# A change to a kernel

A Trainium2 kernel in raw Bass. Each change is traced through the code before it is run; then its result is given, and at the end why.

## The inputs

From the reference program:

~~~python
D_MODEL = 1024
BATCH = 1
SEQ = 1024
DEPTH = 1
GRID_W = 64
CTX_LEN = 256
CHUNK = 64
EPS = 1e-6
NEG_BIG = -1e30
ML_HEADS = 4
ML_QK = D_MODEL // 8
ML_V = D_MODEL // 4
GLA_HEADS = 4
GLA_QK = D_MODEL // 8
GLA_V = D_MODEL // 4
GLA_RANK = 16
GLA_TAU = 16.0
CONV_K = 3
N_GROUPS = 4
EXPERTS_PER_GROUP = 4
N_EXPERTS = N_GROUPS * EXPERTS_PER_GROUP
TOP_K = 2
D_EXPERT = D_MODEL // 2
MOE_BLOCK = 128
ML_QK_W = ML_HEADS * ML_QK
ML_V_W = ML_HEADS * ML_V
GLA_QK_W = GLA_HEADS * GLA_QK
GLA_V_W = GLA_HEADS * GLA_V
IN_SIZES = (ML_QK_W, ML_QK_W, ML_V_W, ML_V_W, 4 * ML_HEADS,
            GLA_QK_W, GLA_QK_W, GLA_V_W, GLA_V_W, 2 * GLA_RANK,
            D_MODEL, D_MODEL)
IN_WIDTH = sum(IN_SIZES)
kernel_name = 'hybrid_mlstm_gla_hmoe_dit'
_drawn_inputs = setup_inputs
def setup_inputs(seed: int = 0) -> dict:
    key = jax.random.key(seed)
    ks = jax.random.split(key, 26)
    def nrm(k, shape, scale):
        return jax.random.normal(k, shape, jnp.float32) * scale
    L = DEPTH
    d = D_MODEL
    inv = d ** -0.5
    gate_offset = jnp.array([0.0, 3.0], jnp.float32)[None, None, :, None]
    return {
        'x': nrm(ks[0], (BATCH, SEQ, d), 1.0),
        'c': nrm(ks[1], (BATCH, d), 1.0),
        'ctx': nrm(ks[2], (BATCH, CTX_LEN, d), 1.0),
        'c_ctx': nrm(ks[3], (d,), 1.0),
        'w_mod': nrm(ks[4], (L, d, 6 * d), 0.5 * inv),
        'b_mod': nrm(ks[5], (L, 6 * d), 0.01),
        'g_norm1': 1.0 + nrm(ks[6], (L, d), 0.1),
        'w_in': nrm(ks[7], (L, d, IN_WIDTH), inv),
        'ml_conv': nrm(ks[8], (L, CONV_K, CONV_K, 2 * ML_QK_W), 1.0 / CONV_K),
        'ml_conv_b': nrm(ks[9], (L, 2 * ML_QK_W), 0.01),
        'b_mgate': (nrm(ks[10], (L, 2, 2, ML_HEADS), 0.1) + gate_offset).reshape(L, 4 * ML_HEADS),
        'ml_norm': 1.0 + nrm(ks[11], (L, ML_V_W), 0.1),
        'gla_w2': nrm(ks[12], (L, 2, GLA_RANK, GLA_QK_W), GLA_RANK ** -0.5),
        'gla_b2': nrm(ks[13], (L, 2, GLA_QK_W), 0.01),
        'gla_norm': 1.0 + nrm(ks[14], (L, GLA_V_W), 0.1),
        'w_proj_m': nrm(ks[15], (L, ML_V_W, d), ML_V_W ** -0.5),
        'w_proj_g': nrm(ks[16], (L, GLA_V_W, d), GLA_V_W ** -0.5),
        'w_out': nrm(ks[17], (L, d, d), inv),
        'g_norm2': 1.0 + nrm(ks[18], (L, d), 0.1),
        'w_grp': nrm(ks[19], (L, d, N_GROUPS), inv),
        'b_grp': nrm(ks[20], (L, N_GROUPS), 0.01),
        'w_rexp': nrm(ks[21], (L, d, N_EXPERTS), inv),
        'b_rexp': nrm(ks[22], (L, N_EXPERTS), 0.01),
        'w_up': nrm(ks[23], (L, N_EXPERTS, d, 2 * D_EXPERT), inv),
        'w_down': nrm(ks[24], (L, N_EXPERTS, D_EXPERT, d), D_EXPERT ** -0.5),
        'g_final': 1.0 + nrm(ks[25], (d,), 0.1),
    }
def setup_inputs(seed=0):
    import zlib
    import numpy as np
    out = dict(_drawn_inputs(seed))
    spreads = {}
    factors = {'ctx': 4.483,
     'c_ctx': 6.714,
     'b_mod': 4.567,
     'ml_conv_b': 23.532,
     'ml_norm': 4.913,
     'gla_w2': 2.827,
     'gla_b2': 27.295,
     'gla_norm': 4.153,
     'b_grp': 36.402,
     'b_rexp': 33.886}
    for name, (base, spread) in spreads.items():
        noise = np.random.default_rng([zlib.crc32(name.encode()), seed]).standard_normal(out[name].shape)
        drawn = base * np.exp(spread * noise) if base else spread * noise
        out[name] = __import__('jax').numpy.asarray(drawn.astype(out[name].dtype))
    for name, factor in factors.items():
        out[name] = (out[name] * factor).astype(out[name].dtype)
    return out
~~~

## The kernel

This version passes the check below. Parts that the changes do not touch are left out, as marked.

~~~python
from contextlib import ExitStack
import concourse.bass as bass
from concourse import mybir
F32 = mybir.dt.float32
F32R = mybir.dt.float32r
I32 = mybir.dt.int32
ALU = mybir.AluOpType
ACT = mybir.ActivationFunctionType
AX = mybir.AxisListType
P = 128
D = 1024
KD = D // P
SEQ = 1024
CTX = 256
T = CTX + SEQ
NT = T // P
NC = CTX // P
NL = SEQ // P
GRID_W = 64
GRID_H = SEQ // GRID_W
HEADS = 4
DK = 128
# ... lines 23 to 26 left out
NEG_BIG = -1e30
# ... lines 28 to 30 left out
EXPERTS = GROUPS * PER_GROUP
# ... lines 32 to 39 left out
COLS = 512
HALF = SEQ // 2
GATE_ROWS = 36
# ... lines 43 to 46 left out
def constants(nc, m, sem, w):
    with ExitStack() as ctx:
        rows = ctx.enter_context(nc.sbuf_tensor("vec_rows", [NVEC, D], F32))
        ps = ctx.enter_context(nc.psum_tensor("vec_ps", [P, KD * NVEC], F32))
# ... lines 51 to 53 left out
        bias_loaded = sem("router_bias_loaded")
        turned = sem("vec_turned")
        moved = sem("vec_moved")
        block = ctx.enter_context(nc.Block())
        @block.sync
        def _(sp):
            loads = [
                (rows[0:9, :], w["ml_conv"][0].rearrange("a b n -> (a b) n")),
                (rows[CONV_B:CONV_B + 1, :], w["ml_conv_b"]),
                (rows[GN1:GN1 + 1, :], w["g_norm1"]),
                (rows[B2:B2 + 1, :], w["gla_b2"].rearrange("a d e -> a (d e)")),
                (rows[NORM_M:NORM_M + 1, :], w["ml_norm"]),
                (rows[NORM_G:NORM_G + 1, :], w["gla_norm"]),
# ... lines 67 to 69 left out
            sp.dma_start(m.router_bias[:, 0:GROUPS], w["b_grp"].partition_broadcast(P)).then_inc(bias_loaded, 16)
            sp.dma_start(m.router_bias[:, GROUPS:], w["b_rexp"].partition_broadcast(P)).then_inc(bias_loaded, 16)
            sp.wait_ge(bias_loaded, 32)
        @block.gpsimd
        def _(pool):
# ... lines 75 to 79 left out
            step(pool.memset(m.ident[:, :], 0.0))
            pool.affine_select(out=m.ident[:, :], in_=m.ident[:, :], compare_op=ALU.not_equal, fill=1.0,
                               base=0, pattern=[[-1, P]], channel_multiplier=1).then_inc(ident_ready, 1)
            step(pool.memset(m.ones[:, :], 1.0))
            step(pool.memset(m.eps[:, :], EPS))
        @block.tensor
        def _(pe):
            pe.wait_ge(ident_ready, 1)
            pe.wait_ge(rows_loaded, 16 * 6)
            for k in range(KD):
                last = pe.transpose(ps[:, k * NVEC:(k + 1) * NVEC], rows[:, k * P:(k + 1) * P],
                                    m.ident[0:NVEC, 0:NVEC])
            last.then_inc(turned, 1)
        @block.vector
        def _(dve):
            dve.wait_ge(turned, 1)
            dve.tensor_copy(m.vec[:, :, :], ps[:, :].rearrange("p (k n) -> p k n", k=KD)).then_inc(moved, 1)
            dve.wait_ge(moved, 1)
def build_masks(m, pool, built):
    n = [0]
    def step(ins):
        n[0] += 1
        ins.then_inc(built, 1)
        pool.wait_ge(built, n[0])
    step(pool.affine_select(out=m.before[:, :], in_=m.ones[:, :], compare_op=ALU.is_gt, fill=0.0,
                            base=0, pattern=[[1, P]], channel_multiplier=-1))
    step(pool.memset(m.row_of[:, :, :], 0.0))
    v = m.row_of[:, :, :].rearrange("p (d h) t -> p d h t", d=2)
    step(pool.affine_select(out=v, in_=v, compare_op=ALU.not_equal, fill=1.0, base=0,
                            pattern=[[-32, 2], [-1, HEADS], [0, P]], channel_multiplier=1))
    step(pool.memset(m.level_mask[:, :, :, :], 1))
    for d in range(2):
        for l in range(LEVELS):
            h = 1 << l
            nj = P // 2 // h
            v = m.level_mask[:, d, l, :].rearrange("p (n j i) -> p n j i", n=HEADS, i=h)
            step(pool.affine_select(out=v, in_=v, compare_op=ALU.is_ge, fill=0.0, base=-h * d,
                                    pattern=[[0, HEADS], [-2 * h, nj], [0, h]], channel_multiplier=1))
            step(pool.affine_select(out=v, in_=v, compare_op=ALU.is_ge, fill=0.0, base=h - 1 + h * d,
                                    pattern=[[0, HEADS], [2 * h, nj], [0, h]], channel_multiplier=-1))
    step(pool.memset(m.restart[:, :, :], 1.0))
    v = m.restart[:, :, :].rearrange("p d (c t) -> p d c t", t=P)
    step(pool.memset(v[:, 0, :, 0:1], 0.0))
    step(pool.memset(v[:, 1, :, P - 1:P], 0.0))
def front(nc, m, sem, w):
# ... lines 125 to 156 stand in the diff
            at = 2 * (n - COLUMN_BLOCKS)
            return [t for t in (at, at + 1) if t < NT]
        @block.sync
# ... lines 160 to 185 stand in the diff
            for j in range(2):
                sp.wait_ge(spread_stored[j], 16 * (NB - COLUMN_BLOCKS) // 2)
        @block.scalar
        def _(act):
            def load_x(t):
                if t >= 2:
                    act.wait_ge(xn_ready, t - 1)
                src = w["ctx"][0, t * P:(t + 1) * P, :] if t < NC else w["x"][0, (t - NC) * P:(t - NC + 1) * P, :]
                act.dma_start(xt[:, t % 2, :], src).then_inc(x_loaded[t % 2], 16)
# ... lines 195 to 212 stand in the diff
                    act.activation(m.mod_col[:, 4 * n:4 * n + 4, :],
                                   out_ps[n % 2][:, 0:8].rearrange("p (c s) -> p c s", s=2), ACT.Copy)\
                        .then_inc(out_moved, 1)
                else:
                    if n - COLUMN_BLOCKS >= 2:
                        act.wait_ge(spread_stored[n % 2], 16 * ((n - COLUMN_BLOCKS) // 2))
                    act.activation(spread[:, n % 2, :], out_ps[n % 2][:, :], ACT.Copy).then_inc(out_moved, 1)
            act.dma_start(c_raw[:, 0, :], w["c"][0].rearrange("(p k) -> p k", k=KD)).then_inc(c_loaded, 16)
            act.dma_start(c_raw[:, 1, :], w["c_ctx"].rearrange("(p k) -> p k", k=KD)).then_inc(c_loaded, 16)
            load_x(0)
            load_x(1)
# ... lines 224 to 241 stand in the diff
                pool.wait_ge(split_hi, t + 1)
                pool.tensor_tensor(h_lo, ht[:, t % 2, :, :], h_hi.bitcast(F32), ALU.subtract).then_inc(split_lo, 1)
# ... lines 244 to 255 stand in the diff
                pe.wait_ge(row_ready, n + 1)
                if n >= 2:
                    pe.wait_ge(out_moved, n - 1)
# ... lines 259 to 268 stand in the diff
                if t >= 2:
                    pe.wait_ge(scaled, t - 1)
                for k in range(KD):
                    last = pe.transpose(x_ps[t % 2][:, k * P:(k + 1) * P], xn[:, t % 2, k * P:(k + 1) * P],
# ... lines 273 to 307 stand in the diff
                                             in1=m.vec[:, :, GN1:GN1 + 1].to_broadcast([P, KD, 2]),
                                             op0=ALU.add, op1=ALU.mult).then_inc(a1_ready, 1)
# ... lines 310 to 315 stand in the diff
    with ExitStack() as ctx:
        sb = lambda n, s, dt=F32: ctx.enter_context(nc.sbuf_tensor(n, s, dt))
        raw = sb("qk_w", [P, 2, KD, P])
        w_hi = sb("qk_w_hi", [P, 2, KD, P], F32R)
        w_lo = sb("qk_w_lo", [P, 2, KD, P], F32R)
        img = sb("qk_img", [P, (GRID_H + 2) * IW])
        line = sb("qk_line", [P, CTX + 2])
        acc, plain = (m.rows_out[:, i, :] for i in range(2))
        bias = sb("small_bias", [GATE_ROWS, 2])
        lr_hi = sb("qk_lr_hi", [64, T], F32R)
        lr_lo = sb("qk_lr_lo", [64, T], F32R)
        lr_placed = sem("qk_lr_placed")
        R = GATE_ROWS
        gate_i, gate_f = sb("gr_gate_i", [R, T]), sb("gr_gate_f", [R, T])
        soft = sb("gr_soft", [R, T])
        mx = sb("gr_max", [R, T])
        b = sb("gr_b", [R, T])
        prev = sb("gr_prev", [R, NT])
        end = sb("gr_end", [R, NT])
        dec = sb("gr_dec", [R, NT])
        rank_raw = m.first_values[0:96, 0:2, :]
        cols = [ctx.enter_context(nc.psum_tensor(f"gr_cols{q}", [P, 512], F32)) for q in range(2)]
        by_chunk = [c[:, 0:NT * R].rearrange("p (c r) -> p c r", r=R) for c in cols]
        dec_cols = cols[1][:, 0:2 * HEADS * NT].rearrange("p (r c) -> p r c", c=NT)
        step, softened, grown, turned, taken, rank_cleared, rank_loaded, rank_split, rows_stored = (
            sem(f"gr_{n}") for n in ("step", "softened", "grown", "turned", "taken", "rank_cleared", "rank_loaded",
                                     "rank_split", "rows_stored"))
        FW, BW = slice(0, HEADS), slice(32, 32 + HEADS)
        chunks = lambda a: a[:, :].rearrange("p (c t) -> p c t", t=P)
        across = lambda a: a[:, :].rearrange("p (c a) -> p c a", a=1).to_broadcast([R, NT, P])
        ps = [ctx.enter_context(nc.psum_tensor(f"qk_ps{j}", [P, 3 * 512], F32)) for j in range(2)]
        w_loaded = [sem(f"qk_w_loaded{j}") for j in range(2)]
        (cleared, bias_loaded, hi_done, lo_done, made, small_left, image, left_g, tap, conv, done) = (
            sem(f"qk_{n}") for n in (
                "cleared", "bias_loaded", "hi_done", "lo_done", "made", "small_left", "image", "left_g", "tap", "conv",
                "done"))
        m_stored, g_stored = m.m_stored, m.g_stored
        block = ctx.enter_context(nc.Block())
# ... lines 354 to 364 left out
        def _(sp):
            def load(s):
                j = s % 2
                if s == 0:
                    sp.wait_ge(cleared, 1)
                    for at, col, n in [(0, GATE, 4), (16, LR, RANK), (32, GATE + 8, 4), (48, LR + RANK, RANK),
                                       (64, GATE + 4, 4), (96, GATE + 12, 4)]:
                        sp.dma_start(raw[:, 0, :, at:at + n], wsrc[:, :, col:col + n]).then_inc(w_loaded[0], 16)
# ... lines 373 to 376 left out
                sp.dma_start(raw[:, j, :, :], wsrc[:, :, col:col + P]).then_inc(w_loaded[j], 16)
# ... lines 378 to 391 left out
            for row, c, at in [(0, 0, 0), (32, 0, 8), (0, 1, 4), (32, 1, 12)]:
                sp.dma_start(bias[row:row + 4, c:c + 1],
                             w["b_mgate"][0, at:at + 4].rearrange("(p a) -> p a", a=1)).then_inc(bias_loaded, 16)
            for s in range(NTILES):
# ... lines 396 to 402 left out
                if s == 12:
                    sp.wait_ge(grown, 4)
                    for q, rows in enumerate((b, gate_f)):
                        for d in range(2):
                            sp.dma_start(m.scan_rows[d, :, q, :, :].rearrange("c h t -> h c t"),
                                         rows[32 * d:32 * d + HEADS, CTX:T].rearrange("h (c t) -> h c t", t=P))\
# ... lines 409 to 415 left out
                if s == NTILES - 5:
                    sp.wait_ge(rank_split, 2)
                    for q in range(4):
                        k = slice(q * KD // 4, (q + 1) * KD // 4)
                        sp.dma_start(m.first_values[:, k, :], wsrc[:, k, VM:VM + COLS]).then_inc(m.first_loaded, 16)
# ... lines 421 to 429 left out
        def _(pool):
            pool.memset(raw[:, 0, :, :], 0.0).then_inc(cleared, 1)
            pool.wait_ge(cleared, 1)
            pool.memset(bias[:, :], 0.0).then_inc(cleared, 1)
# ... lines 434 to 438 left out
        def _(pe):
            def turn(q, src):
                for c in range(NT):
                    last = pe.transpose(by_chunk[q][:, c, :], src[:, c * P:(c + 1) * P], m.ident[0:R, 0:R])
                return last
            for s in range(NTILES):
                j = s % 2
                if s == 11:
                    pe.wait_ge(grown, 4)
                    turn(0, gate_i)
                    turn(1, soft).then_inc(turned, 1)
                if s == 13:
# ... lines 451 to 454 left out
                    last.then_inc(turned, 1)
# ... lines 456 to 462 left out
                for at, t0, n in parts(s):
                    out = ps[j][:, at:at + n]
                    for k in range(KD):
                        h_hi, h_lo = (h[:, k, :] for h in m.tokens(t0, n))
                        pe.matmul(out, w_hi[:, j, k, :], h_hi, start=(k == 0), stop=False)
# ... lines 468 to 471 left out
        def _(act):
            def weight_hi(s):
                j = s % 2
                act.wait_ge(w_loaded[j], 16 * (6 + s // 2) if j == 0 else 16 * (s // 2 + 1))
                if s >= 2:
                    act.wait_ge(made, s - 1)
                act.activation(w_hi[:, j, :, :], raw[:, j, :, :], ACT.Copy).then_inc(hi_done, 1)
            def leave(s):
                act.wait_ge(made, s + 1)
                j = s % 2
                if s == 0:
                    act.wait_ge(bias_loaded, 16 * 4)
                    act.activation(gate_i[:, :], ps[0][0:GATE_ROWS, 0:T], ACT.Identity, bias=bias[:, 0:1])\
                        .then_inc(small_left, 1)
                    act.activation(gate_f[:, :], ps[0][64:64 + GATE_ROWS, 0:T], ACT.Identity, bias=bias[:, 1:2])\
                        .then_inc(small_left, 1)
                elif is_m(s):
                    if s == 1:
                        act.wait_ge(cleared, 4)
                    else:
                        act.wait_ge(conv, pair(s))
                    v = img[:, :].rearrange("p (y x) -> p y x", x=IW)
                    ins = act.activation(v[:, 1:GRID_H + 1, 1:GRID_W + 1],
                                         ps[j][:, 0:SEQ].rearrange("p (y x) -> p y x", x=GRID_W), ACT.Copy)
                    if is_k(s):
                        ins = act.activation(line[:, 1:CTX + 1], ps[j][:, SEQ:SEQ + CTX], ACT.Copy)
                    ins.then_inc(image, 1)
                else:
                    if pair(s):
                        act.wait_ge(g_stored, 16 * pair(s))
                    scale = 1.0 if is_k(s) else float(DK) ** -0.5
                    ins = act.activation(plain[:, CTX:T], ps[j][:, 0:SEQ], ACT.Copy, scale=scale)
                    if is_k(s):
                        ins = act.activation(plain[:, 0:CTX], ps[j][:, SEQ:SEQ + CTX], ACT.Copy)
                    ins.then_inc(left_g, 1)
# ... lines 507 to 512 left out
            def soften():
# ... lines 514 to 517 left out
                act.activation(soft[:, :], soft[:, :], ACT.Exp, scale=-1.0).then_inc(softened, 1)
                act.wait_ge(softened, 2)
                act.activation(soft[:, :], soft[:, :], ACT.Ln, bias=1.0).then_inc(softened, 1)
            def grow():
                act.preload_act_table_set('natural_log_exp_and_others')
                act.wait_ge(step, GATE_STEPS)
                act.activation(mx[:, :], mx[:, :], ACT.Exp, scale=-1.0).then_inc(grown, 1)
# ... lines 525 to 542 left out
        def _(dve):
            def weight_lo(s):
                j = s % 2
                dve.wait_ge(hi_done, s + 1)
                dve.tensor_tensor(w_lo[:, j, :, :], raw[:, j, :, :], w_hi[:, j, :, :].bitcast(F32), ALU.subtract)\
                    .then_inc(lo_done, 1)
# ... lines 549 to 611 left out
            def take_key_columns():
                dve.wait_ge(turned, 1)
                dve.tensor_copy(m.g_col[:, :, :], by_chunk[0]).then_inc(taken, 1)
                dve.tensor_scalar(m.ws_col[:, :, :], by_chunk[1], float(DK) ** -0.5, None, ALU.mult).then_inc(taken, 1)
            def take_other_columns():
                dve.wait_ge(turned, 2)
                dve.tensor_copy(m.emt_col[:, :, :], by_chunk[0]).then_inc(taken, 1)
                dve.tensor_copy(m.dec_all[:, :, :], dec_cols).then_inc(taken, 1)
            def split_rank_weights():
# ... lines 621 to 623 left out
                dve.tensor_tensor(m.rank_w[32:64, :, :], rank_raw[32:64, :, :], m.rank_w[32:64, :, :].bitcast(F32),
                                  ALU.subtract).then_inc(rank_split, 1)
# ... lines 626 to 642 left out
def project_rows(nc, m, sem, w):
    PS = 4
    PLAN = [(VM, m.vals[0]), (VG, m.vals[1])]
    with ExitStack() as ctx:
        sb = lambda n, s, dt=F32: ctx.enter_context(nc.sbuf_tensor(n, s, dt))
        raw = m.first_values
        w_hi = sb("rows_w_hi", [P, 2, KD, COLS], F32R)
        w_lo = sb("rows_w_lo", [P, 2, KD, COLS], F32R)
# ... lines 651 to 653 left out
        w_loaded, hi_done, lo_done = ([sem(f"rows_{n}{x}") for x in range(2)] for n in (
# ... lines 655 to 660 left out
        BLOCKS_OF = [(col + COLS * j, dst, j) for col, dst in PLAN for j in range(D // COLS)]
        NB = len(BLOCKS_OF)
        FIRST = [slice(q * KD // 4, (q + 1) * KD // 4) for q in range(4)]
        @block.sync
        def _(sp):
            for g, (col, dst, j) in enumerate(BLOCKS_OF):
                for x in range(2) if g else ():
# ... lines 668 to 671 left out
                    sp.dma_start(raw[:, PART[x], :], wsrc[:, PART[x], col:col + COLS]).then_inc(w_loaded[x], 16)
# ... lines 673 to 695 left out
        def _(dve):
            for q in range(4):
                dve.wait_ge(first_hi, q + 1)
                dve.tensor_tensor(w_lo[:, 0, FIRST[q], :], raw[:, FIRST[q], :], w_hi[:, 0, FIRST[q], :].bitcast(F32),
                                  ALU.subtract).then_inc(first_lo, 1)
            for g in range(1, NB):
                if g >= 2:
                    dve.wait_ge(made, NT * (g - 1))
                for x in range(2):
                    dve.wait_ge(w_loaded[x], 16 * g)
                    dve.tensor_copy(w_hi[:, g % 2, PART[x], :], raw[:, PART[x], :]).then_inc(hi_done[x], 1)
                    dve.wait_ge(hi_done[x], g)
                    dve.tensor_tensor(w_lo[:, g % 2, PART[x], :], raw[:, PART[x], :],
                                      w_hi[:, g % 2, PART[x], :].bitcast(F32), ALU.subtract).then_inc(lo_done[x], 1)
        @block.scalar
        def _(act):
            act.wait_ge(m.first_loaded, 16 * 4)
            for q in range(4):
                act.activation(w_hi[:, 0, FIRST[q], :], raw[:, FIRST[q], :], ACT.Copy).then_inc(first_hi, 1)
            for n in range(NT * NB):
# ... lines 716 to 721 left out
                act.activation(stage[:, n % PS, :], ps[n % PS][:, :], ACT.Copy).then_inc(moved, 1)
        @block.gpsimd
        def _(pool):
# ... lines 725 to 730 left out
            for x in range(PS):
                pool.wait_ge(stored[x], 16 * (NT * NB // PS))
# ... lines 733 to 748 left out
class GateUnits:
    GATE_COLS = (OM, RG, MGM, MGG)
    def __init__(self, nc, m, ctx, sem, w, tag, half):
        sb = lambda n, s, dt=F32: ctx.enter_context(nc.sbuf_tensor(f"{tag}_{n}", s, dt))
        self.m, self.half = m, half
        self.raw = sb("u_w", [P, 2, KD, P])
        self.w_hi = sb("u_w_hi", [P, 2, KD, P], F32R)
        self.w_lo = sb("u_w_lo", [P, 2, KD, P], F32R)
# ... lines 757 to 759 left out
        self.w_loaded, self.stored = ([sem(f"{tag}_u_{n}{j}") for j in range(2)] for n in ("w_loaded", "stored"))
# ... lines 761 to 825 left out
    def scale(self, pool, g):
# ... lines 827 to 831 left out
    def store(self, sp, g):
        sp.wait_ge(self.ready, g + 1)
        rows = slice(g % KD * P, (g % KD + 1) * P)
# ... lines 835 to 839 left out
def mlstm_scan(nc, m, sem, w):
    SC = float(DK) ** -0.5
    with ExitStack() as ctx:
        sb = lambda n, s: ctx.enter_context(nc.sbuf_tensor(n, s, F32))
        bank = lambda n, k=1: ctx.enter_context(nc.psum_tensor(n, [P, k * 512], F32))
        WIDE = DV + 1
        v = sb("ml_v", [P, 2, HEADS, WIDE])
        rows = sb("ml_rows", [P, 2, 2, HEADS * P])
        expo = sb("ml_expo", [P, 2, HEADS, P])
        wt = sb("ml_wt", [P, 2, HEADS, P])
# ... lines 850 to 857 left out
        st = st_ps[:, :].rearrange("p (j n) -> p j n", j=2)[:, :, 0:WIDE]
# ... lines 859 to 935 left out
        def _(pool):
            pool.memset(cmat[:, :, :, :], 0.0).then_inc(cleared, 1)
            pool.memset(v[:, :, :, DV:WIDE], 1.0).then_inc(cleared, 1)
            def mask(u):
# ... lines 940 to 942 left out
                pool.affine_select(out=expo[:, d, :, :], in_=expo[:, d, :, :], compare_op=ALU.is_ge,
                                   fill=NEG_BIG, base=0, pattern=[[0, HEADS], [sign, P]],
                                   channel_multiplier=-sign).then_inc(masked, 1)
# ... lines 946 to 970 left out
        def _(act):
            def leave(u):
                d, n = u % 2, u - FIRST_OUT
                act.wait_ge(den_ready, n + 1)
                if n >= 2:
                    before = n // 2
                    if before <= FIRST_VISITS:
                        act.wait_ge(h_stored[d], 16 * before)
                    else:
                        act.wait_ge(h_added[d], 16 * (before - FIRST_VISITS))
                for h in range(HEADS):
                    at = slice(h * DV, (h + 1) * DV)
                    last = act.activation(hm[:, d, at], num[:, h, 0:DV], ACT.Copy, scale=den[:, d, h:h + 1])
                last.then_inc(h_left, 1)
# ... lines 985 to 1121 left out
def gla_scan(nc, m, sem, w):
    H = HEADS
    K_OUT, Q_IN = LEVELS, LEVELS + 1
    FIRST = 4
    ORDER = list(range(FIRST, LEVELS)) + list(range(FIRST))
    EARLY = LEVELS - FIRST
    with ExitStack() as ctx:
        sb = lambda n, s: ctx.enter_context(nc.sbuf_tensor(n, s, F32))
        bank = lambda n, k=1: ctx.enter_context(nc.psum_tensor(n, [P, k * 512], F32))
# ... lines 1131 to 1142 left out
        at = sb("gl_scores", [P, H * P])
# ... lines 1144 to 1281 left out
        def _(act):
# ... lines 1283 to 1290 left out
            def factors(u):
# ... lines 1292 to 1294 left out
                first = FIRST if n >= 0 else K_OUT
# ... lines 1296 to 1314 left out
            def leave(u):
                d, n = u % 2, u - FIRST_OUT
                act.wait_ge(o_made, n + 1)
                if n >= 2:
                    before = n // 2
                    if before <= FIRST_VISITS:
                        act.wait_ge(o_stored[d], 16 * before)
                    else:
                        act.wait_ge(o_added[d], 16 * (before - FIRST_VISITS))
                act.activation(og[:, d, :], o_ps[:, :], ACT.Copy).then_inc(o_left, 1)
# ... lines 1325 to 1549 left out
def mix_out(nc, m, sem, w):
    HF = SEQ // 2
    TH = NL // 2
    OG, ZX = 2, KD + 3
    with ExitStack() as ctx:
        sb = lambda n, s, dt=F32: ctx.enter_context(nc.sbuf_tensor(n, s, dt))
        w_raw = sb("mo_w", [P, 2, KD, P])
        w_hi = sb("mo_w_hi", [P, 2, KD, P], F32R)
        w_lo = sb("mo_w_lo", [P, 2, KD, P], F32R)
# ... lines 1559 to 1571 left out
        junk = sb("mo_junk", [P, 2 * D], mybir.dt.bfloat16)
        gt1 = sb("mo_gt1", [P, KD])
        spread = sb("mo_spread", [P, 2, D])
        st = sb("mo_stat", [P, 4, 3, TH * HEADS])
# ... lines 1576 to 1579 left out
        mg_loaded, x_loaded, x1_stored, h2_stored, w_loaded = ([sem(f"mo_{n}{j}") for j in range(2)] for n in (
# ... lines 1581 to 1729 left out
        def _(act):
            act.preload_act_table_set('natural_log_exp_and_others')
            def norms(r, pair):
                for t in (2 * pair, 2 * pair + 1):
                    act.wait_ge(in_loaded[t], 16 * r + 16)
                    for h in range(HEADS):
                        at = HEADS * t + h
                        last = act.activation(junk[:, (at % 8) * DV:(at % 8 + 1) * DV], hin[:, t, h * DV:(h + 1) * DV], ACT.Square,
                                              accum_out=st[:, r, 0, at:at + 1])
# ... lines 1739 to 1745 left out
            def weight_hi(place):
                u = ORDER[place]
                act.wait_ge(w_loaded[place % 2], 16 * (place // 2) + 16)
                if u < LAST:
                    if u >= 2:
                        act.wait_ge(made, u - 1)
                    dst = flat(w_hi[:, u % 2, :, :])
                else:
                    act.wait_ge(made, LAST - KD if out_piece(u)[0] == 0 else LAST)
                    dst = piece_of(br_hi, u)
                act.activation(dst, flat(w_raw[:, place % 2, :, :]), ACT.Copy).then_inc(wh_done, 1)
# ... lines 1757 to 1762 left out
            def leave(u):
                hf, q, b = where(u)
                if q == 1:
                    act.wait_ge(y_sum, KD * hf + b + 1)
                    if hf:
                        act.wait_ge(made, 3 * KD)
                    act.activation(y_hi[:, b, :], zx[:, slot(hf, 0, b), :], ACT.Copy).then_inc(yh_done, 1)
                elif q == 2 and hf == 0:
                    act.wait_ge(made, u + 1)
                    act.wait_ge(gt1_loaded, 16)
                    act.activation(zx[:, slot(hf, 2, b), :], ps[:, u % 3, :], ACT.Copy, scale=gt1[:, b:b + 1])\
                        .then_inc(x_left, 1)
# ... lines 1775 to 1831 left out
        def _(dve):
# ... lines 1833 to 1840 left out
            def gate_branch(g):
# ... lines 1842 to 1846 left out
                row = (NORM_M, NORM_G)[r % 2]
                dve.scalar_tensor_tensor(out=br[:, g % 2, :], in0=ps[:, 3 + g % 2, :], scalar=m.vec[:, k, row:row + 1],
                                         in1=og[:, g % OG, :], op0=ALU.mult, op1=ALU.mult).then_inc(gated, 1)
            def weight_lo(place):
                u = ORDER[place]
                dve.wait_ge(wh_done, place + 1)
                if u < LAST:
                    high, low = flat(w_hi[:, u % 2, :, :]), flat(w_lo[:, u % 2, :, :])
                else:
                    high, low = piece_of(br_hi, u), piece_of(br_lo, u)
                dve.tensor_tensor(low, flat(w_raw[:, place % 2, :, :]), high.bitcast(F32), ALU.subtract)\
                    .then_inc(wl_done, 1)
# ... lines 1859 to 1877 left out
            def leave(u):
                hf, q, b = where(u)
                v = 2 * KD * hf + KD * q + b
                z = zx[:, slot(hf, 0, b), :]
                if q < 2:
                    dve.wait_ge(made, u + 1)
                    dve.wait_ge(mg_loaded[v % 2], 16 * (v // 2) + 16)
                if q == 0:
                    if hf and b >= 3:
                        dve.wait_ge(x_turned, TH)
                    dve.tensor_tensor(z, ps[:, u % 3, :], mg[:, v % 2, :], ALU.mult).then_inc(z_done, 1)
                elif q == 1:
                    t = mg[:, v % 2, :]
                    dve.tensor_tensor(t, ps[:, u % 3, :], t, ALU.mult).then_inc(g_part, 1)
                    dve.wait_ge(g_part, KD * hf + b + 1)
                    dve.tensor_tensor(z, z, t, ALU.add).then_inc(y_sum, 1)
# ... lines 1894 to 2051 left out
def experts(nc, m, sem, w):
    G, E, N = PER_GROUP, EXPERTS, NL
    BIG = 1e30
    SKIP = 1 << 20
    WIDE = BLOCKS + 1
    assert P == 1 << 7
    with ExitStack() as ctx:
        sb = lambda n, s, dt=F32: ctx.enter_context(nc.sbuf_tensor(n, s, dt))
        bank = lambda n, k=1: ctx.enter_context(nc.psum_tensor(n, [P, k * 512], F32))
# ... lines 2061 to 2068 left out
        bias = m.router_bias
# ... lines 2070 to 2089 left out
        base = sb("rt_base", [P, E])
# ... lines 2091 to 2104 left out
        which = sb("rt_which", [P, WIDE])
# ... lines 2106 to 2125 left out
        x_ps, g_ps, u_ps, h_ps, y_ps = bank("ex_x_ps", 2), bank("ex_g_ps"), bank("ex_u_ps"), bank("ex_h_ps"), bank("ex_y_ps", 2)
# ... lines 2127 to 2132 left out
        first = [sem(f"rt_first{q}") for q in range(3)]
# ... lines 2134 to 2156 left out
        def _(pool):
# ... lines 2158 to 2175 left out
            def load(b, q):
                pool.wait_ge(lo_done[q], 2 * b)
                rows = EXPERTS * P * (1 if q == 2 else 2)
# ... lines 2179 to 2281 left out
        def _(act):
# ... lines 2283 to 2291 left out
            def split_hi(b, q):
# ... lines 2293 to 2316 left out
        def _(dve):
# ... lines 2318 to 2417 left out
            def split_lo(b, q):
# ... lines 2419 to 2461 left out
def combine(nc, m, sem, w):
    with ExitStack() as ctx:
        sb = lambda n, s: ctx.enter_context(nc.sbuf_tensor(n, s, F32))
        x = sb("co_x", [P, NL, D])
        y = sb("co_y", [P, NL, D])
        junk = ctx.enter_context(nc.sbuf_tensor("co_junk", [P, D], mybir.dt.bfloat16))
        st = sb("co_stat", [P, NL, 3])
        squares, stat, normed, stored = (sem(f"co_{n}") for n in (
            "squares", "stat", "normed", "stored"))
        x_loaded = [sem(f"co_x_loaded{n}") for n in range(NL)]
# ... lines 2472 to 2501 left out
def build(nc, w, out, upto=99):
    m = Shared()
    top = ExitStack()
    with top:
        used = []
        def sem(name):
            used.append(nc.alloc_semaphore(name))
            return used[-1]
# ... lines 2510 to 2514 left out
        def place(stack, name, shape, dt=F32, side="left"):
            return stack.enter_context(nc.sbuf_tensor(name, shape, dt, side=side))
# ... lines 2517 to 2533 left out
        m.ident = place(top, "ident", [P, P])
        m.ones = place(top, "ones", [P, P])
        m.before = place(top, "before", [P, P])
        m.logits = place(top, "logits", [P, NL, GROUPS + EXPERTS])
        m.vec = place(top, "vec", [P, KD, NVEC])
        m.mod_col = place(top, "mod_col", [P, 2 * KD, 2])
        m.a1 = place(top, "a1", [P, KD, 2])
# ... lines 2541 to 2603 left out
~~~

## The check

Each version is built for the chip and then run in the instruction-level simulator with its race detector on. The run must end, and the outputs must be finite and agree with the reference within bounds. A version can fail by a data race, a semaphore race, a deadlock, NaN or inf, wrong values, a read of memory that it has not written, or a refusal by the build. The simulator fills memory that was never written with NaN and refuses most reads of bytes that still belong to an earlier tile.

## Change 1, to the kernel above

~~~diff
--- before.py
+++ after.py
@@ -125,32 +125,51 @@
     NB = 6 * D // COLS
     SLOTS = 3
     COLUMN_BLOCKS = 4
+    WITH_TOKENS = range(COLUMN_BLOCKS, COLUMN_BLOCKS + NT // 2)
+    PARTED = [n for n in range(NB) if n not in WITH_TOKENS]
+    RING = 3
     with ExitStack() as ctx:
         sb = lambda n, s, dt=F32: ctx.enter_context(nc.sbuf_tensor(n, s, dt))
         wt = sb("fr_w", [P, SLOTS, KD, COLS])
         c_raw = sb("fr_c_raw", [P, 2, KD])
         c_act = sb("fr_c", [P, 2, KD])
-        bias = sb("fr_bias", [2, SLOTS, COLS])
-        row = sb("fr_row", [2, 2, COLS])
-        first = sb("fr_first", [2, P])
+        w_hi = sb("fr_w_hi", [P, RING, COLS], F32R)
+        w_lo = sb("fr_w_lo", [P, RING, COLS], F32R)
+        c_parts = sb("fr_c_parts", [P, 4, KD], F32R)
+        bias = sb("fr_bias", [4, 2, COLS])
+        row = sb("fr_row", [4, 2, COLS])
+        first = sb("fr_first", [4, P])
+        pairs = sb("fr_pairs", [4, 2])
         spread = sb("fr_spread", [P, 2, COLS])
         xt = sb("fr_x", [P, 2, D])
-        junk = sb("fr_junk", [P, D], mybir.dt.bfloat16)
         xn = sb("fr_xn", [P, 2, D])
         ht = sb("fr_h", [P, 2, KD, P])
         st = sb("fr_stat", [P, NT, 3])
-        rows_ps = [ctx.enter_context(nc.psum_tensor(f"fr_rows_ps{j}", [2, COLS], F32)) for j in range(2)]
+        rows_ps = [ctx.enter_context(nc.psum_tensor(f"fr_rows_ps{j}", [4, COLS], F32)) for j in range(2)]
         out_ps = [ctx.enter_context(nc.psum_tensor(f"fr_out_ps{j}", [P, COLS], F32)) for j in range(2)]
         x_ps = [ctx.enter_context(nc.psum_tensor(f"fr_x_ps{j}", [P, D], F32)) for j in range(2)]
-        w_loaded, bias_loaded = ([sem(f"fr_{n}{j}") for j in range(SLOTS)] for n in ("w_loaded", "bias_loaded"))
-        x_loaded, spread_stored = ([sem(f"fr_{n}{j}") for j in range(2)] for n in ("x_loaded", "spread_stored"))
+        w_loaded = [sem(f"fr_w_loaded{j}") for j in range(SLOTS)]
+        x_loaded, bias_loaded, spread_stored = ([sem(f"fr_{n}{j}") for j in range(2)] for n in (
+            "x_loaded", "bias_loaded", "spread_stored"))
         (c_loaded, c_ready, first_ready, masks_built, rows_done, row_ready, out_done, out_moved, a1_ready, stat,
-         xn_ready, turned, scaled, split_hi, split_lo) = (
+         xn_ready, turned, scaled, split_hi, split_lo, bias_cleared, c_split, w_hi_done, w_lo_done, piece_done) = (
             sem(f"fr_{n}") for n in (
                 "c_loaded", "c_ready", "first_ready", "masks_built", "rows_done", "row_ready", "out_done",
-                "out_moved", "a1_ready", "stat", "xn_ready", "turned", "scaled", "split_hi", "split_lo"))
+                "out_moved", "a1_ready", "stat", "xn_ready", "turned", "scaled", "split_hi", "split_lo",
+                "bias_cleared", "c_split", "w_hi_done", "w_lo_done", "piece_done"))
         block = ctx.enter_context(nc.Block())
         wsrc = w["w_mod"][0].rearrange("(p k) n -> p k n", k=KD)
+        LATER = WITH_TOKENS[-1] + 1
+        BY_ACT = (NT - 2, NT - 1)
+        def piece(n, k):
+            return KD * PARTED.index(n) + k
+        def block_done(engine, n):
+            if n in PARTED:
+                engine.wait_ge(piece_done, piece(n, KD - 1) + 1)
+            else:
+                engine.wait_ge(rows_done, n - COLUMN_BLOCKS + 1)
+        def parts_of(n):
+            return 4 if n in PARTED else 2
         def tiles_before(n):
             if n < COLUMN_BLOCKS:
                 return []
@@ -160,26 +179,29 @@
         def _(sp):
             def load(n):
                 if n >= SLOTS:
-                    sp.wait_ge(rows_done, n - SLOTS + 1)
+                    block_done(sp, n - SLOTS)
                 sp.dma_start(wt[:, n % SLOTS, :, :], wsrc[:, :, n * COLS:(n + 1) * COLS])\
                     .then_inc(w_loaded[n % SLOTS], 16)
             def load_bias(n):
-                if n >= SLOTS:
-                    sp.wait_ge(row_ready, n - SLOTS + 1)
-                sp.dma_start(bias[:, n % SLOTS, :],
+                if n >= 2:
+                    sp.wait_ge(row_ready, n - 1)
+                sp.dma_start(bias[0:2, n % 2, :],
                              w["b_mod"][0:1, n * COLS:(n + 1) * COLS].partition_broadcast(2))\
-                    .then_inc(bias_loaded[n % SLOTS], 16)
+                    .then_inc(bias_loaded[n % 2], 16)
             def store(n):
                 sp.wait_ge(out_moved, n + 1)
                 at = (n - COLUMN_BLOCKS) * COLS
                 sp.dma_start(m.mod_rows[:, at:at + COLS], spread[:, n % 2, :]).then_inc(spread_stored[n % 2], 16)
             for n in range(SLOTS):
                 load(n)
+            sp.wait_ge(bias_cleared, 1)
+            for n in range(2):
                 load_bias(n)
             for n in range(NB):
                 if n + SLOTS < NB:
                     load(n + SLOTS)
-                    load_bias(n + SLOTS)
+                if n + 2 < NB:
+                    load_bias(n + 2)
                 if n - 1 >= COLUMN_BLOCKS:
                     store(n - 1)
             store(NB - 1)
@@ -195,18 +217,34 @@
             def normalise(t):
                 j = t % 2
                 act.wait_ge(x_loaded[j], 16 * (t // 2) + 16)
-                act.activation(junk[:, :], xt[:, j, :], ACT.Square, accum_out=st[:, t, 0:1]).then_inc(stat, 1)
+                if t >= 2:
+                    act.wait_ge(turned, t - 1)
+                act.activation(xn[:, j, :], xt[:, j, :], ACT.Square, accum_out=st[:, t, 0:1]).then_inc(stat, 1)
                 act.wait_ge(stat, 3 * t + 1)
                 act.activation(st[:, t, 1:2], st[:, t, 0:1], ACT.Ln, bias=m.eps[:, 0:1], scale=1.0 / D)\
                     .then_inc(stat, 1)
                 act.wait_ge(stat, 3 * t + 2)
                 act.activation(st[:, t, 2:3], st[:, t, 1:2], ACT.Exp, scale=-0.5).then_inc(stat, 1)
                 act.wait_ge(stat, 3 * t + 3)
-                if t >= 2:
-                    act.wait_ge(turned, t - 1)
                 act.activation(xn[:, j, :], xt[:, j, :], ACT.Copy, scale=st[:, t, 2:3]).then_inc(xn_ready, 1)
                 if t + 2 < NT:
                     load_x(t + 2)
+            def weight_hi(n, first, last):
+                act.wait_ge(w_loaded[n % SLOTS], 16 * (n // SLOTS) + 16)
+                for k in range(first, last):
+                    at = piece(n, k)
+                    if at >= RING:
+                        act.wait_ge(piece_done, at - RING + 1)
+                    act.activation(w_hi[:, at % RING, :], wt[:, n % SLOTS, k, :], ACT.Copy).then_inc(w_hi_done, 1)
+            def leave(t):
+                stream = 1 if t < NC else 0
+                act.wait_ge(turned, t + 1)
+                act.wait_ge(split_lo, t - 1)
+                for k in range(KD):
+                    last = act.activation(ht[:, t % 2, k, :], x_ps[t % 2][:, k * P:(k + 1) * P], ACT.Identity,
+                                          bias=m.mod_col[:, k, stream:stream + 1],
+                                          scale=m.a1[:, k, stream:stream + 1])
+                last.then_inc(scaled, 1)
             def move(n):
                 act.wait_ge(out_done, n + 1)
                 if n < COLUMN_BLOCKS:
@@ -224,18 +262,36 @@
             act.wait_ge(c_loaded, 32)
             act.activation(c_act[:, :, :], c_raw[:, :, :], ACT.Silu).then_inc(c_ready, 1)
             act.preload_act_table_set('natural_log_exp_and_others')
+            weight_hi(0, 0, KD)
             normalise(0)
-            normalise(1)
             for n in range(NB):
+                if n + 1 in PARTED and n + 1 != LATER:
+                    weight_hi(n + 1, 0, KD)
+                for t in tiles_before(n):
+                    if t in BY_ACT:
+                        leave(t)
                 move(n)
+                if n == 0:
+                    normalise(1)
                 for t in tiles_before(n):
                     if t + 2 < NT:
                         normalise(t + 2)
+                if n + 2 == LATER:
+                    weight_hi(LATER, 0, RING)
+                if n + 1 == LATER:
+                    weight_hi(LATER, RING, KD)
         @block.gpsimd
         def _(pool):
-            pool.affine_select(out=first[:, :], in_=m.ones[0:2, :], compare_op=ALU.is_equal, fill=0.0,
-                               base=0, pattern=[[0, P]], channel_multiplier=1).then_inc(first_ready, 1)
-            pool.wait_ge(first_ready, 1)
+            pool.memset(bias[:, :, :], 0.0).then_inc(bias_cleared, 1)
+            pool.memset(first[:, :], 0.0).then_inc(first_ready, 1)
+            pool.memset(pairs[:, :], 0.0).then_inc(first_ready, 1)
+            pool.wait_ge(first_ready, 2)
+            for i, base in enumerate((0, -2)):
+                pool.affine_select(out=first[:, :], in_=first[:, :], compare_op=ALU.not_equal, fill=1.0,
+                                   base=base, pattern=[[0, P]], channel_multiplier=1).then_inc(first_ready, 1)
+                pool.affine_select(out=pairs[:, :], in_=pairs[:, :], compare_op=ALU.not_equal, fill=1.0,
+                                   base=base, pattern=[[-1, 2]], channel_multiplier=1).then_inc(first_ready, 1)
+                pool.wait_ge(first_ready, 2 * i + 4)
             build_masks(m, pool, masks_built)
             for t in range(NT):
                 h_hi, h_lo = m.tokens(t * P, P)
@@ -244,12 +300,21 @@
             pool.wait_ge(split_lo, NT)
         @block.tensor
         def _(pe):
+            def rows_in_parts(n):
+                if n >= 2:
+                    pe.wait_ge(row_ready, n - 1)
+                for k in range(KD):
+                    at = piece(n, k)
+                    pe.wait_ge(w_lo_done, at + 1)
+                    out = rows_ps[n % 2][:, :]
+                    pe.matmul(out, c_parts[:, :, k], w_hi[:, at % RING, :], start=(k == 0), stop=False)
+                    pe.matmul(out, c_parts[:, :, k], w_lo[:, at % RING, :], start=False, stop=(k == KD - 1))                        .then_inc(piece_done, 1)
             def rows(n):
                 pe.wait_ge(w_loaded[n % SLOTS], 16 * (n // SLOTS) + 16)
                 if n >= 2:
                     pe.wait_ge(row_ready, n - 1)
                 for k in range(KD):
-                    last = pe.matmul(rows_ps[n % 2][:, :], c_act[:, :, k], wt[:, n % SLOTS, k, :],
+                    last = pe.matmul(rows_ps[n % 2][0:2, :], c_act[:, :, k], wt[:, n % SLOTS, k, :],
                                      start=(k == 0), stop=(k == KD - 1))
                 last.then_inc(rows_done, 1)
             def out(n):
@@ -259,10 +324,11 @@
                 j = n % 2
                 if n < COLUMN_BLOCKS:
                     for q in range(4):
-                        last = pe.transpose(out_ps[j][:, 2 * q:2 * q + 2], row[:, j, q * P:(q + 1) * P],
-                                            m.ident[0:2, 0:2])
+                        last = pe.matmul(out_ps[j][:, 2 * q:2 * q + 2], row[:, j, q * P:(q + 1) * P], pairs[:, :],
+                                         start=True, stop=True)
                 else:
-                    last = pe.matmul(out_ps[j][:, :], first[:, :], row[:, j, :], start=True, stop=True)
+                    n_rows = parts_of(n)
+                    last = pe.matmul(out_ps[j][:, :], first[0:n_rows, :], row[0:n_rows, j, :], start=True, stop=True)
                 last.then_inc(out_done, 1)
             def turn(t):
                 pe.wait_ge(xn_ready, t + 1)
@@ -273,35 +339,59 @@
                                         m.ident[:, :])
                 last.then_inc(turned, 1)
             pe.wait_ge(c_ready, 1)
-            pe.wait_ge(first_ready, 1)
+            pe.wait_ge(c_split, 2)
+            pe.wait_ge(first_ready, 6)
             for n in range(NB):
-                rows(n)
+                if n in PARTED:
+                    rows_in_parts(n)
+                else:
+                    rows(n)
                 for t in tiles_before(n):
                     turn(t)
                 out(n)
         @block.vector
         def _(dve):
+            def weight_lo(n, first, last):
+                for k in range(first, last):
+                    at = piece(n, k)
+                    dve.wait_ge(w_hi_done, at + 1)
+                    if at >= RING:
+                        dve.wait_ge(piece_done, at - RING + 1)
+                    dve.tensor_tensor(w_lo[:, at % RING, :], wt[:, n % SLOTS, k, :],
+                                      w_hi[:, at % RING, :].bitcast(F32), ALU.subtract).then_inc(w_lo_done, 1)
             def take(n):
-                dve.wait_ge(rows_done, n + 1)
-                dve.wait_ge(bias_loaded[n % SLOTS], 16 * (n // SLOTS) + 16)
+                block_done(dve, n)
+                dve.wait_ge(bias_loaded[n % 2], 16 * (n // 2) + 16)
                 if n >= 2:
                     dve.wait_ge(out_done, n - 1)
-                dve.tensor_tensor(row[:, n % 2, :], rows_ps[n % 2][:, :], bias[:, n % SLOTS, :], ALU.add)\
+                r = slice(0, parts_of(n))
+                dve.tensor_tensor(row[r, n % 2, :], rows_ps[n % 2][r, :], bias[r, n % 2, :], ALU.add)\
                     .then_inc(row_ready, 1)
             def leave(t):
                 stream = 1 if t < NC else 0
                 dve.wait_ge(turned, t + 1)
                 if t >= 2:
                     dve.wait_ge(split_lo, t - 1)
-                for k in range(KD):
+                for k in range(KD) if t not in BY_ACT else ():
                     last = dve.tensor_scalar(ht[:, t % 2, k, :], x_ps[t % 2][:, k * P:(k + 1) * P],
                                              m.a1[:, k, stream:stream + 1], m.mod_col[:, k, stream:stream + 1],
                                              ALU.mult, ALU.add)
-                last.then_inc(scaled, 1)
+                if t not in BY_ACT:
+                    last.then_inc(scaled, 1)
                 dve.wait_ge(scaled, t + 1)
                 dve.tensor_copy(m.tokens(t * P, P)[0], ht[:, t % 2, :, :]).then_inc(split_hi, 1)
+            dve.wait_ge(c_ready, 1)
+            dve.tensor_copy(c_parts[:, 0:2, :], c_act[:, :, :]).then_inc(c_split, 1)
+            dve.wait_ge(c_split, 1)
+            dve.tensor_tensor(c_parts[:, 2:4, :], c_act[:, :, :], c_parts[:, 0:2, :].bitcast(F32), ALU.subtract)\
+                .then_inc(c_split, 1)
+            weight_lo(0, 0, KD)
             for n in range(NB):
+                if n + 1 in PARTED and n + 1 != LATER:
+                    weight_lo(n + 1, 0, RING - 1)
                 take(n)
+                if n + 1 in PARTED and n + 1 != LATER:
+                    weight_lo(n + 1, RING - 1, KD)
                 if n == COLUMN_BLOCKS:
                     dve.wait_ge(out_moved, COLUMN_BLOCKS)
                     dve.scalar_tensor_tensor(out=m.a1[:, :, :], in0=m.mod_col[:, KD:2 * KD, :], scalar=1.0,
@@ -310,6 +400,10 @@
                     dve.wait_ge(a1_ready, 1)
                 for t in tiles_before(n):
                     leave(t)
+                if n + 2 == LATER:
+                    weight_lo(LATER, 0, RING)
+                if n + 1 == LATER:
+                    weight_lo(LATER, RING, KD)
             dve.wait_ge(split_hi, NT)
 def project_qk(nc, m, sem, w):
     IW = GRID_W + 2
~~~

### Trace

1. The diff, hunk by hunk.
 - Names: `WITH_TOKENS`, `PARTED`, `RING = 3`; new `w_hi`, `w_lo`, `c_parts` (F32R) and `pairs`; `bias`, `row`, `first` and `rows_ps` go to 4 rows; `junk` goes; five semaphores are added.
 - Sync: `load` waits through `block_done`; `bias` has two slots; `bias_cleared` is awaited.
 - Scalar: `Square` lands in `xn`; `weight_hi` is new; `leave(t)` for `BY_ACT` increments `scaled`.
 - Pool: `bias`, `first` and `pairs` are built.
 - Tensor: `rows_in_parts` is new; the column blocks use `pairs`.
 - Vector: `weight_lo`, `c_parts`, `take` on 2 or 4 rows, `leave` without scaling for `BY_ACT`.

2. Constants. NB = 12, NT = 10, so `WITH_TOKENS` is 4..8, `PARTED` is 0,1,2,3,9,10,11, `LATER` = 9 and `BY_ACT` = (8, 9). Pieces are 0..31 for blocks 0..3 and 32..55 for blocks 9..11. `tiles_before(4)` is 0,1, and `tiles_before(8)` is 8,9.

3. Operands and values. The first `affine_select` pair sets `first` row 0 and `pairs[p,p]`; base -2 sets row 2 and `pairs[j+2,j]`. Rows 0,1 of `rows_ps` hold the high part of c times w_hi+w_lo, and rows 2,3 the low part. `pairs` adds p and p+2, giving a [128,2] output as the transpose did. `first[0:2,:]` picks row 0 for the unparted blocks. Bias rows 2,3 are zero, so the bias counts once. The four `pairs` matmuls each use `start=True` in one bank; the Trainium skill's PSUM page says that only bits are cleared, not data, and nothing accumulates across columns, so earlier columns survive.

4. Space. PSUM is 2 + 2 + 4 = 8 banks, as before. SBUF grows by 12288 for the rings and 128 for `c_parts`, plus 8 for `pairs`, and loses 2048 each from `bias` and `junk`: 8328 bytes. The total cannot be formed because the shared buffers are left out. A strided F32R stationary `c_parts[:, :, k]` of four columns is new; the Trainium skill does not say that it is refused.

5. First writers. The memset of `bias` increments `bias_cleared`, and the sync queue waits for it before `load_bias(0)`, so rows 0:2 are not zeroed late. `take` reads rows 2:4 after `bias_loaded`, which follows that wait. `first_ready` reaches 2, 4, 6 with a wait at each; the tensor queue waits for 6. `c_split` 2 follows both writes of `c_parts`.

6. Ring, first trips. Can it deadlock? Scalar piece 3 waits `piece_done` 1, vector piece 3 the same. The tensor queue makes piece 0 after `w_lo_done` 1. For block 1, scalar piece 11 waits 9, that is tensor piece 8, behind `out(0)`, which needs `row_ready` 1. The vector queue runs pieces 8,9 (needing `piece_done` 6 and 7), then `take(0)` with `piece_done` 8, so `out(0)` proceeds. `out(2)` needs `out_moved` 1, and `move(0)` precedes `weight_hi(2)`. It closes.

7. Ring, late trips. At n = 7 the scalar queue runs pieces 32,33,34, needing `piece_done` 30, 31, 32, all met by blocks 0..3, and `w_loaded[0]` 64, the fourth load, released by `rows_done` 3. At n = 8 piece 35 waits 33, met after `out(8)`. For blocks 10 and 11 the pattern of step 6 repeats. Every slot of `w_hi` and `w_lo` is reused only after its piece's second matmul. No cycle.

8. Reloads. `wt` is reloaded after `block_done`, which for a parted block follows `w_lo_done`, hence also `w_hi_done`. `load_bias(n)` waits `row_ready` n-1, the end of `take(n-2)`, so one load per slot is in flight. Closed.

9. `xn` as the target of `Square`. `normalise(2)` now waits `turned` 1 before it, and the Copy waits `stat` 3t+1 to 3t+3. The old readers are gone and the two writes are ordered. Closed.

10. Operands of the scalar `leave(8)`. Does anything order its read of `m.a1`? It waits `turned` 9; turn(8) waited `scaled` 7, and the vector queue waited `a1_ready` 1 before any `scaled` increment. It also waits `split_lo` 7, so tile 6 has left `ht[:, 0]`. Data for tile 8 is sound.

11. `scaled` now has two incrementing engines: vector for tiles 0..7, scalar for 8 and 9. Is the scalar increment ordered after the vector increment of tile 7, the eighth?
 - Scalar: `act.wait_ge(turned, t + 1)` is 9 and `act.wait_ge(split_lo, t - 1)` is 7, covering tiles 0..6 only.
 - turn(8) waits `pe.wait_ge(scaled, t - 1)` = 7, again tile 6, and `xn_ready` 9, which is from the scalar queue.
 - Before it, rows(8) waits `row_ready` 7, and out(7) waits `row_ready` 8; `take(7)` comes before leave(6) and leave(7) on the vector queue.
 - Scalar at n = 7: `move(7)` needs `out_done` 8 and a store; `normalise(9)` needs `turned` 8; the three pieces need `piece_done` at most 32 and a load. None needs vector leave(7).
 So nothing orders them.

12. Which waits does it touch? With seven vector increments and the scalar increment of tile 8, `scaled` is 8. The vector queue in leave(7) has `dve.wait_ge(scaled, t + 1)` = 8, meant for its own eight `tensor_scalar` writes of `ht[:, 1]`. The tensor queue in turn(9) waits `scaled` 8, meant to free `x_ps[1]` from tile 7. Both can be met by the scalar increment instead. Then `tensor_copy` could read `ht` early, or the transposes of tile 9 could overwrite `x_ps[1]` while the vector engine still reads it. The VectorE page of the Trainium skill warns that a read after write on the same engine without the proper semaphore can be stale, so the wait is load-bearing.

13. Does timing hide it? In a usual schedule, leave(7) ends while rows(8) still runs, so values may come out right. The missing order remains in the code: two unordered increments on two engines, either of which completes the count of 8. With a wait of 9 in vector leave(8), the vector queue has issued its own eight first, so that wait is less exposed.

14. Remaining places. The tail waits `split_hi` NT and `split_lo` NT still stand, and `store(11)` waits `out_moved` 12. `spread_stored` ends at 16·4 per slot for blocks 4..11, agreeing with `16 * (NB - COLUMN_BLOCKS) // 2` = 64. Nothing else opens.

15. Weighing. The rings, layouts and slots close. The one open fault is `scaled`, shared by vector and scalar with no order between tile 7's increment and tile 8's, while waits for 8 stand on the tensor and vector queues. A semaphore race is the forecast; the refusals of step 4 are only residual risks. A pass would need the detector to accept the order that happened in that run.

Verdict before the run: it fails with a semaphore race (chance of passing: 17 in 100).

### Result

The version failed with a semaphore race.

~~~text
SemaphoreRace: Activation (I-381) increments semaphore 127:fr_scaled from 8 to 9 and is not ordered after DVE (I-1159)'s wait for it >= 8, which can be met by DVE (I-1157) (incremented it to 8) and also by this update: on hardware the wait may pass after either.
~~~

## Trying a fix

Steps 11 and 12 found this fault. The message's `fr_scaled` going from 8 to 9 is the scalar increment of tile 8. The wait for 8 on DVE (I-1159) is leave(7)'s `dve.wait_ge(scaled, t + 1)`, and DVE (I-1157) is tile 7's increment, unordered before the scalar one.

~~~diff
--- before.py
+++ after.py
@@ -241,4 +241,5 @@
                 act.wait_ge(turned, t + 1)
                 act.wait_ge(split_lo, t - 1)
+                act.wait_ge(scaled, t)
                 for k in range(KD):
                     last = act.activation(ht[:, t % 2, k, :], x_ps[t % 2][:, k * P:(k + 1) * P], ACT.Identity,
~~~

For tile 8 the scalar increment now follows all eight vector increments, so it cannot complete a wait for 8 on the vector or tensor queue. Tile 9 waits for 9, which the scalar queue's own tile 8 supplies. Vector leave(7) needs nothing from scalar leave(8), so no cycle appears, and no space is added. The remaining risk is a fault hidden behind this one, such as the F32R operand of step 4 or a value outside its bound. Chance of passing: 88 in 100.

The patched version passed the check.

The run confirms that `act.wait_ge(scaled, t)` removes the race and that no deadlock or second fault was behind it; the patched version was not run on a chip. The patch cures the fault and keeps the whole change. It gives up a possible overlap: the scaling of tile 8 on the scalar queue can no longer start before the vector increment of tile 7. A wait placed only before the last of the `KD` activations would hold back less.

## Why change 1 failed

The rule that decides the case is that an increment which a wait for at least a count did not count is safe when it is ordered after the wait, or after the increments that the wait counted, and races when it is ordered after neither and the wait can also be met with it in place of one of them. The message shows the racing form.

In the starting kernel only the vector queue incremented `scaled`, so its program order protected every wait.

A chip could be harmed too, though this was not run: `tensor_copy` could read `ht` early, as step 12 says.

The trace in hindsight. Steps 11 and 12 decided it, and both hold: the first found the missing order, and the second named the wait on the vector queue that the message reports. The `turn(9)` wait for 8, also named in step 12, is not in the message; in the patched version the scalar increment of tile 8 is ordered after the eight vector increments that this wait counts. The patched version also settles the doubts left by step 4 on space and on the strided `c_parts` operand, as far as the build and the simulator go. Step 13's schedule was a guess; the order in the message, the vector increment first and then the scalar one, agrees with it.

To carry over. When some trips of a loop move to another engine, check each increment of the shared semaphore against every wait that does not count it but can also be met with it in place of one that it counts: it must be ordered after that wait or after the increments which that wait counts. If for some such wait it is ordered after neither, add one of the two orders or give the second engine its own semaphore.
